# A change to a kernel

A Trainium2 kernel in raw Bass. Each change is traced through the code before it is run; then its result is given, and at the end why.

## The inputs

From the reference program:

~~~python
D_MODEL = 1024
BATCH = 1
SEQ = 512
DEPTH = 2
DEC_BATCH = 8
DEC_SEQ = 4
PAST_LEN = 4096
PAGE_SIZE = 128
MIX_WIDTH = D_MODEL
HEAD_DIM = 64
A_HEADS = 4
A_WIDTH = A_HEADS * HEAD_DIM
A_CHUNK = 128
B_GROUPS = 4
B_WIDTH = MIX_WIDTH // 4
CONV_W = 3
C_HEADS = 8
C_WIDTH = C_HEADS * HEAD_DIM
RET_CHUNK = 128
ROPE_BASE = 10000.0
D_FF = -(-8 * D_MODEL // (3 * 256)) * 256
IN_COLS = 2 * A_WIDTH + 3 * B_WIDTH + 4 * C_WIDTH
EPS = 1e-6
kernel_name = 'hybrid_gmlp_shortconv_retention_step'
_drawn_inputs = setup_inputs
def setup_inputs(seed: int = 0) -> dict:
    key = jax.random.key(seed)
    ks = jax.random.split(key, 24)
    nrm = jax.random.normal
    f32 = jnp.float32
    return {
        'x_prompt': nrm(ks[0], (BATCH, SEQ, D_MODEL), f32),
        'x_sample': nrm(ks[1], (DEC_BATCH, DEC_SEQ, D_MODEL), f32),
        'state_ret': nrm(ks[2], (DEPTH, DEC_BATCH, C_HEADS, HEAD_DIM, HEAD_DIM), f32),
        'state_conv': nrm(ks[3], (DEPTH, DEC_BATCH, CONV_W - 1, B_WIDTH), f32),
        'w_in': nrm(ks[4], (DEPTH, D_MODEL, IN_COLS), f32) * D_MODEL ** -0.5,
        'w_out': nrm(ks[5], (DEPTH, MIX_WIDTH, D_MODEL), f32) * MIX_WIDTH ** -0.5,
        'w_s': nrm(ks[6], (DEPTH, A_HEADS, A_CHUNK, A_CHUNK), f32) * A_CHUNK ** -0.5,
        'b_s': 1.0 + 0.1 * nrm(ks[7], (DEPTH, A_HEADS, A_CHUNK), f32),
        'ln_g': 1.0 + 0.05 * nrm(ks[8], (DEPTH, A_WIDTH), f32),
        'ln_b': 0.02 * nrm(ks[9], (DEPTH, A_WIDTH), f32),
        'conv_w': nrm(ks[10], (DEPTH, CONV_W, B_WIDTH), f32) * CONV_W ** -0.5,
        'g_pre_mix': 1.0 + 0.05 * nrm(ks[11], (DEPTH, D_MODEL), f32),
        'g_post_mix': 1.0 + 0.05 * nrm(ks[12], (DEPTH, D_MODEL), f32),
        'g_pre_ffn': 1.0 + 0.05 * nrm(ks[13], (DEPTH, D_MODEL), f32),
        'g_post_ffn': 1.0 + 0.05 * nrm(ks[14], (DEPTH, D_MODEL), f32),
        'w_gate': nrm(ks[15], (DEPTH, D_MODEL, D_FF), f32) * D_MODEL ** -0.5,
        'w_up': nrm(ks[16], (DEPTH, D_MODEL, D_FF), f32) * D_MODEL ** -0.5,
        'w_down': nrm(ks[17], (DEPTH, D_FF, D_MODEL), f32) * D_FF ** -0.5,
    }
def setup_inputs(seed=0):
    import zlib
    import numpy as np
    out = dict(_drawn_inputs(seed))
    spreads = {}
    factors = {'ln_b': 2.877}
    for name, (base, spread) in spreads.items():
        noise = np.random.default_rng([zlib.crc32(name.encode()), seed]).standard_normal(out[name].shape)
        drawn = base * np.exp(spread * noise) if base else spread * noise
        out[name] = __import__('jax').numpy.asarray(drawn.astype(out[name].dtype))
    for name, factor in factors.items():
        out[name] = (out[name] * factor).astype(out[name].dtype)
    return out
~~~

## The kernel

This version passes the check below. Parts that the changes do not touch are left out, as marked.

~~~python
from contextlib import ExitStack
import numpy as np
import concourse.bass as bass
from concourse import mybir
F32 = mybir.dt.float32
F32R = mybir.dt.float32r
ACT = mybir.ActivationFunctionType
ALU = mybir.AluOpType
P = 128
DEPTH, D, FF = 2, 1024, 2816
SEQ, DB, DS = 512, 8, 4
NS = DB * DS
T = SEQ + NS
H2 = T // 2
CH = 128
NC = SEQ // CH
HEADS, HD, AHEADS = 8, 64, 4
HP = HEADS // 2
# ... lines 19 to 28 left out
DOWN = [(pair, sum(ks[:i]), nk)
        for pair, ks in enumerate(3 * [[4, 4, 4, 4, 4, 2]] + [[2, 2, 2, 2, 4, 4, 4, 2]])
        for i, nk in enumerate(ks)]
# ... lines 32 to 38 left out
TASKS_AFTER = {
    4: ["setup_weights"], 5: ["setup_rows"], 6: ["turn_k0", "turn_k1"], 7: ["turn_k2", "turn_k3"],
    8: ["turn_v0", "turn_v1"], 9: ["turn_v2"], 10: ["turn_v3"], 13: ["scores0"], 14: ["turn_av"],
    15: ["turn_av_s"], 16: ["chunk0"], 17: ["mix_tokens", "norm_o0"], 18: ["chunk1"],
    19: ["mix_tokens_s", "norm_o1"], 20: ["chunk2"], 21: ["norm_o2"], 22: ["chunk3"],
    23: ["attend_s", "norm_o3"], 24: ["norm_o4", "state_s0"], 25: ["state_s1"],
# ... lines 45 to 51 stand in the diff
C_ID, C_BLK, C_CDEC, C_CDECS, C_KDEC, C_KDECS, C_BMASK, C_REP, C_SEL = 0, 128, 256, 260, 264, 272, 280, 288, 320
N_CONST = 576
T_DM, T_DMS, T_COS, T_SIN, T_QD, T_QDS, T_TRIL, T_TRILS = 0, 1024, 1280, 1824, 2368, 2880, 2912, 3040
N_TAB = 3072
def tables():
    f = np.float32
# ... lines 58 to 84 left out
    half = HD // 2
# ... lines 86 to 101 left out
class Signal:
    def __init__(self, sem, per_layer):
        self.sem, self.per, self.n = sem, per_layer, 0
    def at(self, layer, n):
        return layer * self.per + n
VEC_OWN = 37
class Own(Signal):
    def mark(self, ins):
        ins.then_inc(self.sem, 1)
        self.n += 1
        return self.n
def build(nc, x_prompt, x_sample, state_ret, state_conv, w_in, w_out, w_s, b_s, ln_g, ln_b, conv_w,
# ... lines 114 to 116 left out
    with ctx:
        at = [(nc.sbuf_base + 31) // 32 * 32]
# ... lines 119 to 136 left out
        r_post = sb("r_post", [P, 1, T])
        acc = sb("acc", [P, 2, T])
        E = [sb(f"evac{i}", [P, 2, T]) for i in range(2)]
# ... lines 140 to 149 left out
        at[0] = mix0
# ... lines 151 to 188 left out
        at[0] = mix0
        xrow = sb("xrow", [P, NC + 1, D])
        ident = cst[:, C_ID:C_ID + P]
        ps = ctx.enter_context(nc.psum_tensor("ps", [P, 8, 512], F32))
# ... lines 193 to 206 left out
        prm_turned, x_ready = sem("prm_turned"), sem("x_ready")
# ... lines 208 to 222 left out
        y_made = signal("y_made", 2 * 16)
        post_sum = signal("post_sum", 2 * 2)
        post_root = signal("post_root", 2 * 2)
        r_post_made = signal("r_post_made", 2 * 2)
        x_updated = signal("x_updated", 2 * 8)
# ... lines 228 to 251 left out
        vec_own = Own(sem("vec_own"), VEC_OWN)
        block = ctx.enter_context(nc.Block())
        def cols(half):
            return slice(H2 * half, H2 * half + H2)
        def bank_pair(group, half):
            return ps[:, 4 * group + 2 * half:4 * group + 2 * half + 2, 0:H2]
        def load_chunk(eng, c):
# ... lines 259 to 267 stand in the diff
            if pair == 0:
                return acc[:, :, cols(half)]
            e, h = [((1, 0), (0, 0), (1, 1)), ((0, 1), (1, 0), (0, 0))][half][pair - 1]
            return E[e][:, :, cols(h)]
        def alone(eng):
            eng.sem_inc(waits_carried, 1)
        def pair_done(eng, layer, half, done, n, pos, more=0):
            if half == 0:
                eng.wait_ge(done.sem, done.at(layer, n))
            else:
                eng.wait_ge(w_used[pos % RING], USES[pos % RING] * layer + pos // RING + more + 2)
        def over(ap, shape):
            return ap.to_broadcast(shape)
        @block.sync
        def _(sp):
            def load(layer, pos, more, src, nk=4):
                s = pos % RING
                sp.wait_ge(w_used[s], USES[s] * layer + pos // RING + more + 1)
                alone(sp)
                sp.dma_start(w_raw[s][:, 0:nk, :], src).then_inc(w_landed[s], 16)
            def part(w, layer, k0, nk, c0):
                rows = w[bass.ds(layer, 1), P * k0:P * (k0 + nk), bass.ds(c0, 256)]
# ... lines 290 to 294 left out
            with sp.Fori(0, DEPTH) as l:
                for i, c in enumerate(WIN_COLUMNS):
                    for kh in range(2):
                        load(l, 2 * i + kh, 0, part(w_in, l, 4 * kh, 4, 256 * c))
                for n, (c, kh) in enumerate(OUT_ORDER):
                    load(l, OUT0 + n, 0, part(w_out, l, 4 * kh, 4, 256 * c))
                with sp.Fori(0, FT // 2) as j:
                    for i, w in enumerate((w_gate, w_up)):
                        for kh in range(2):
# ... lines 304 to 311 stand in the diff
                part_ = slice(512 * kq, 512 * kq + 512)
                sp.dma_start(dst[:, part_], xrow[0:rows_of(c), c, part_]).then_inc(y_stored.sem, 16)
            sp.wait_ge(y_stored.sem, 16 * 2 * (NC + 1))
        @block.gpsimd
# ... lines 316 to 321 stand in the diff
                alone(pool)
                pool.memset(z_p[:, :, 0:2], 0.0).then_inc(z_zeroed.sem, 1)
                def table_in(dst, src):
                    pool.dma_start(dst, src).then_inc(tables_landed.sem, 16)
                table_in(tab[:], table)
# ... lines 327 to 357 left out
        def _(pe):
            for s in range(RING):
                pe.sem_inc(w_used[s], 1)
            transpose = nc.tensor.transpose
            def unit_half(layer, pos, more, ks, source, group, half, first, last, done=None,
                          tile_ready=lambda k: None, after_two=lambda: None):
                s = pos % RING
                if half == 0:
                    pe.wait_ge(w_hi_made[s], USES[s] * layer + pos // RING + more + 1)
                    pe.wait_ge(w_lo_made[s], USES[s] * layer + pos // RING + more + 1)
                for i, k in enumerate(ks):
# ... lines 369 to 373 left out
                    for ct in range(2):
                        out = ps[:, 4 * group + 2 * half + ct, 0:H2]
                        wh, wl = (w[s][:, i, P * ct:P * ct + P] for w in (w_hi, w_lo))
                        pe.matmul(out, wh, hi[:, cols(half)], start=begins, stop=False)
                        pe.matmul(out, wl, hi[:, cols(half)], start=False, stop=False)
                        mm = pe.matmul(out, wh, lo[:, cols(half)], start=False, stop=ends)
                if half:
                    mm.then_inc(w_used[s], 1)
                elif done is not None:
                    mm.then_inc(done.sem, 1)
            def unit(layer, pos, more, ks, source, group, first, last, done=None, before_half=lambda half: None):
                for half in range(2):
                    before_half(half)
                    unit_half(layer, pos, more, ks, source, group, half, first, last, done)
# ... lines 388 to 397 left out
            def sum_squares(layer, squares, n, sums, bank, half):
                pe.wait_ge(squares.sem, squares.at(layer, n))
                for ct in range(2):
                    mm = pe.matmul(ps[:, bank, 0:H2], ones[:], acc[:, ct, cols(half)],
                                   start=(ct == 0), stop=(ct == 1))
                mm.then_inc(sums.sem, 1)
            def normed_units(layer, norm, pos, dones, out, sum_last=lambda: None):
                for half in range(2):
                    for i in range(4):
                        def h_ready(k):
                            n = 16 * norm + 8 * half + k + 1
                            pe.wait_ge(h_hi_made.sem, h_hi_made.at(layer, n))
                            pe.wait_ge(h_lo_made.sem, h_lo_made.at(layer, n))
                        if half and i == 2:
                            pe.wait_ge(pre_root.sem, pre_root.at(layer, 2 * norm + 1))
                        kh = i % 2
                        unit_half(layer, pos + i, 0, range(4 * kh, 4 * kh + 4), from_h, i // 2, half, kh == 0, kh == 1,
# ... lines 415 to 421 stand in the diff
                pe.wait_ge(pre_root.sem, pre_root.at(layer, 2 * norm + 2))
            pe.wait_ge(eps_set, 2)
            pe.wait_ge(const_landed, 16)
            for c in range(NC + 1):
                if c == NC - 1:
# ... lines 427 to 431 left out
                m = rows_of(c)
                for k in range(KT):
                    tr = transpose(ps[:, 2 * (c % NC) + k // 4, m * (k % 4):m * (k % 4) + m],
                                   xrow[0:m, c, P * k:P * k + P], ident[0:m, 0:m])
                tr.then_inc(turned_in, 1)
                if c == 1:
                    pe.wait_ge(prm_landed, 16 * 5)
                    transpose(ps[:, 7, 0:DEPTH * NPRM], prow[:],
                              ident[0:DEPTH * NPRM, 0:DEPTH * NPRM]).then_inc(prm_turned, 1)
            with pe.Fori(0, DEPTH) as l:
                task = [0]
                def task_done(ins):
                    ins.then_inc(mix_pe.sem, 1)
# ... lines 445 to 447 left out
                def setup_weights():
# ... lines 449 to 452 left out
                    for h in range(AHEADS):
                        tr = transpose(ps[:, 4, P * h:P * h + P], ws_in[:, h, :], ident)
                    task_done(tr)
                def setup_rows():
                    after(spatial_made, 1)
                    for hp in range(2):
                        pe.matmul(ps[:, 7, CH * hp:CH * hp + CH], cst[0:AHEADS, C_SEL + P * hp:C_SEL + P * hp + P],
                                  bs_row[:], start=True, stop=True)
                        transpose(ps[:, 7, 256 + 2 * DB * hp:256 + 2 * DB * (hp + 1)],
                                  sc_in[:, P * hp:P * hp + P], ident[0:2 * DB, 0:2 * DB])
                    first = ws_t[0:DS, :, 0:DS].rearrange("p h (o t) -> p h o t", o=1)
                    task_done(pe.matmul(ps[0:NS, 6, 0:AHEADS * NS].rearrange("p (h b t) -> p h b t", h=AHEADS, t=DS),
                                        cst[0:DS, C_REP:C_REP + NS], over(first, [DS, AHEADS, DB, DS]),
                                        start=True, stop=True))
                def turn(src, bank, dst_c, rows_bank, free):
                    free()
                    for c in range(NC):
                        transpose(ps[:, bank, P * c:P * c + P], src[:, P * c:P * c + P], ident)
                    task_done(transpose(ps[0:NS, rows_bank, dst_c:dst_c + P], src[:, SEQ:T], ident))
# ... lines 472 to 484 left out
                def turn_av():
# ... lines 486 to 488 left out
                    for c in range(NC):
                        for ct in range(2):
                            tr = transpose(ps[:, 6 + c // 2, 256 * (c % 2) + P * ct:256 * (c % 2) + P * ct + P],
                                           E[AV % 2][:, ct, P * c:P * c + P], ident)
                    task_done(tr)
                def turn_av_s():
                    after(probs_made, 1)
                    for ct in range(2):
                        tr = transpose(ps[0:NS, 4, P * ct:P * ct + P], E[AV % 2][:, ct, SEQ:T], ident)
# ... lines 498 to 542 left out
                def attend_s():
# ... lines 544 to 558 left out
                    for ct in range(2):
                        tr = transpose(ps[0:2 + 2 * DB, 5, P * ct:P * ct + P], z_last[:, ct, :], ident)
# ... lines 561 to 630 left out
                for n, (pair, kh) in enumerate(OUT_ORDER):
                    def before(half, pair=pair, kh=kh):
                        if kh == 0:
                            pe.wait_ge(y_made.sem, y_made.at(l, 2 * (2 * pair + half) + 2))
# ... lines 635 to 647 left out
                def post_sums(norm, half):
                    sum_squares(l, post_acc, 6 * norm + 5 + half, post_sum, 2 + half, half)
                for half in range(2):
                    pe.wait_ge(y_made.sem, y_made.at(l, 2 * (6 + half) + 2))
# ... lines 652 to 656 left out
                def ffn_pair(j):
                    for i, (done, out) in enumerate(((gate_done, gate_out), (up_done, up_out))):
                        for kh in range(2):
# ... lines 660 to 662 left out
                            unit(l, FFN0 + 2 * i + kh, j, range(4 * kh, 4 * kh + 4), from_h, i,
                                 kh == 0, kh == 1, done if kh else None, before)
# ... lines 665 to 669 left out
                def down_half(n, half, after_two=lambda: None):
                    pair, k0, nk = DOWN[n]
                    g = pair % 2
                    if k0 == 0:
                        pe.wait_ge(y_made.sem, y_made.at(l, 16 + 2 * (2 * pair + half) + 2))
# ... lines 675 to 681 left out
                              wide_done if ends else None, after_two=after_two)
                for n in range(N_DOWN - DOWN_TAIL):
                    for half in range(2):
                        down_half(n, half)
                for half in range(2):
                    for n in range(N_DOWN - DOWN_TAIL, N_DOWN):
# ... lines 688 to 704 stand in the diff
            load_chunk(act, 0)
            for i, g in enumerate((g_pre_mix, g_post_mix, g_pre_ffn, g_post_ffn)):
                act.dma_start(prow[8 * DEPTH * i:8 * DEPTH * (i + 1), :],
                              g.rearrange("l (t p) -> (l t) p", p=P)).then_inc(prm_landed, 16)
            act.dma_start(prow[DEPTH * CONV:, :],
                          conv_w.rearrange("l w (t p) -> (l w t) p", p=P)).then_inc(prm_landed, 16)
            load_chunk(act, 2)
            act.sem_inc(y_made.sem, 8)
            def split(layer, pos, more=0, nk=4):
                s = pos % RING
                act.wait_ge(w_landed[s], (USES[s] * layer + pos // RING + more + 1) * 16)
                act.activation(w_hi[s][:, 0:nk, :], w_raw[s][:, 0:nk, :], ACT.Copy).then_inc(w_hi_made[s], 1)
            for c in range(NC + 1):
                act.wait_ge(turned_in, c + 1)
                m = rows_of(c)
# ... lines 720 to 723 left out
            with act.Fori(0, DEPTH) as l:
                def after(signal, n):
                    act.wait_ge(signal.sem, signal.at(l, n))
                def pre_half(norm, gain, half, updated, splits):
                    for pair in range(4):
                        updated(pair)
                        for ct in range(2):
                            k = 2 * pair + ct
                            act.activation(h_hi[:, k, cols(half)], x[:, k, cols(half)], ACT.Copy,
                                           scale=prm[:, gain + k:gain + k + 1]).then_inc(h_hi_made.sem, 1)
                        for pos in splits.get(pair, []) if half == 0 else []:
                            split(l, pos)
                        if half and pair >= 2:
                            act.wait_ge(pre_acc.sem, pre_acc.at(l, 6 * norm + pair - 1))
                        act.activation(square_room(half, pair), x[:, 2 * pair:2 * pair + 2, cols(half)],
                                       ACT.Square).then_inc(pre_sq.sem, 1)
                def root_table():
                    act.activation(spare[:], eps[:], ACT.Sqrt)
                def pre_root_half(norm, half):
                    act.wait_ge(pre_sum.sem, pre_sum.at(l, 2 * norm + half + 1))
                    act.activation(r_pre[:, 0, cols(half)], ps[:, 6 - 6 * half, 0:H2], ACT.Sqrt,
                                   bias=eps[:, 0:1], scale=1.0 / D).then_inc(pre_root.sem, 1)
                def post_half(norm, pair, gain, pos, half):
                    group = pair % 2
                    pair_done(act, l, half, wide_done, 4 * norm + pair + 1, pos)
                    if pair == 0 and norm and half == 0:
                        after(f_lo_made, 22)
                    if pair >= 2:
                        act.wait_ge(post_acc.sem, post_acc.at(l, 6 * norm + 2 * (pair - 2) + half + 1))
                    squares = acc if pair == 0 else E[0]
                    act.activation(squares[:, :, cols(half)], bank_pair(group, half), ACT.Square)\
                       .then_inc(post_sq.sem, 1)
                    for ct in range(2):
                        k = 2 * pair + ct
                        act.activation(y[:, k, cols(half)], ps[:, 4 * group + 2 * half + ct, 0:H2], ACT.Copy,
                                       scale=prm[:, gain + k:gain + k + 1]).then_inc(y_made.sem, 1)
                def post_root_half(norm, half):
                    act.wait_ge(post_sum.sem, post_sum.at(l, 2 * norm + half + 1))
                    act.activation(r_post[:, 0, cols(half)], ps[:, 2 + half, 0:H2], ACT.Sqrt,
                                   bias=eps[:, 0:1], scale=1.0 / D).then_inc(post_root.sem, 1)
                split(l, 0)
# ... lines 765 to 772 stand in the diff
                        act.wait_ge(roped.sem, roped.at(l, n))
                    for qd_ in range(4):
                        to = 32 * (qd_ ^ 1)
                        ins = act.activation(acc[to:to + 32], E[pair % 2][32 * qd_:32 * qd_ + 32], ACT.Copy)
                    ins.then_inc(swapped.sem, 1)
# ... lines 778 to 784 left out
                def o_out(c):
                    after(mix_pe, TASK[f"chunk{c}" if c < NC else "attend_s"])
                    if c == NC:
                        o = ps[0:HD, 6, 0:HEADS * NS].rearrange("p (q e i) -> p q e i", q=HP, e=2)
                        after(o_normed, c - 1)
                        for e in range(2):
                            squares = rn[HD * e:HD * e + HD, 0].rearrange("p q i -> p (q i)")[:, 0:HP * NS]
                            ins = act.activation(squares.rearrange("p (q i) -> p q i", q=HP), o[:, :, e], ACT.Square)
                        ins.then_inc(o_squared.sem, 1)
                        after(q_decayed, c)
                        for e in range(2):
                            ins = act.activation(qo[HD * e:HD * e + HD, :, SEQ:T], o[:, :, e], ACT.Copy)
                        ins.then_inc(o_made.sem, 1)
# ... lines 798 to 816 left out
                for u in range(2, N_WIN):
                    if u == 2:
                        pre_root_half(0, 0)
                    split(l, u + LEAD)
# ... lines 821 to 841 left out
                    if u == 21:
                        after(z_made, 1)
                        act.activation(z_last[:, :, 0:2], z_p[:, :, SEQ:SEQ + 2], ACT.Copy)
                        for ct in range(2):
                            ins = act.activation(z_last[:, ct, 2:].rearrange("p (b w) -> p b w", w=2),
                                                 z_s[:, ct, :, DS:DS + 2], ACT.Copy)
                        ins.then_inc(z_last_made.sem, 1)
# ... lines 849 to 862 left out
                for n in range(N_WOUT):
                    split(l, OUT0 + n + LEAD)
                    if n in OUT_LAST:
                        for half in range(2):
                            post_half(0, OUT_LAST[n], G_POST_MIX, OUT0 + n, half)
                            if n == N_WOUT - 1 and half == 0:
                                post_root_half(0, 0)
                for half in range(2):
# ... lines 871 to 877 stand in the diff
                        pre_root_half(1, 0)
                    else:
                        split(l, FFN0 + 2, j)
                        split(l, FFN0 + 3, j)
                    if first:
                        split(l, FFN0 + 4, j)
                        split(l, FFN0 + 5, j)
                        pre_root_half(1, 1)
                    for half in range(2):
                        act.wait_ge(gate_out.sem, gate_out.at(l, j * 2 + half + 1 + 2))
                        act.activation(E[1][:, :, cols(half)], E[0][:, :, cols(half)], ACT.Silu)\
                           .then_inc(silu_made.sem, 1)
                    if not first:
                        split(l, FFN0 + 4, j)
                        split(l, FFN0 + 5, j)
                    for half in range(2):
                        act.wait_ge(f_made.sem, f_made.at(l, j * 2 + half + 1))
                        act.activation(f_hi[:, bass.ds(j * 2, 2), cols(half)], acc[:, :, cols(half)], ACT.Copy)\
# ... lines 896 to 901 left out
                for n, (pair, k0, nk) in enumerate(DOWN):
                    if n + LEAD < N_DOWN:
                        split(l, DOWN0 + n + LEAD, nk=DOWN[n + LEAD][2])
# ... lines 905 to 909 left out
            act.wait_ge(stored.sem, stored.at(DEPTH, 0))
            for n in BY_SCALAR:
                rows_out(act, n, lambda dst, src: act.activation(dst, src, ACT.Copy), final_out)
        @block.vector
        def _(vec):
            vec.sem_inc(gate_out.sem, 2)
            vec.sem_inc(up_out.sem, 2)
            def split(layer, pos, more=0, nk=4):
                s = pos % RING
                vec.wait_ge(w_hi_made[s], USES[s] * layer + pos // RING + more + 1)
                vec.tensor_tensor(w_lo[s][:, 0:nk, :], w_raw[s][:, 0:nk, :], w_hi[s][:, 0:nk, :], ALU.subtract)\
                   .then_inc(w_lo_made[s], 1)
            for c in range(NC + 1):
                vec.wait_ge(turned_in, c + 1)
                m = rows_of(c)
                vec.tensor_copy(x[:, 4:8, P * c:P * c + m],
                                ps[:, 2 * (c % NC) + 1, 0:4 * m].rearrange("p (k t) -> p k t", k=4))\
                   .then_inc(turned_in_low, 1)
                if c == 1:
# ... lines 929 to 936 stand in the diff
                    vec.wait_ge(signal.sem, signal.at(l, n))
                def then(ins):
                    after(vec_own, vec_own.mark(ins))
                def low_tiles(norm, gain, half, pair):
                    for k in (2 * pair, 2 * pair + 1):
                        vec.wait_ge(h_hi_made.sem, h_hi_made.at(l, 16 * norm + 8 * half + k + 1))
                        vec.scalar_tensor_tensor(h_lo[:, k, cols(half)], x[:, k, cols(half)],
                                                 prm[:, gain + k:gain + k + 1], h_hi[:, k, cols(half)],
                                                 ALU.mult, ALU.subtract).then_inc(h_lo_made.sem, 1)
                def add_squares(norm, half):
                    for pair in range(1, 4):
                        n = 6 * norm + 3 * half + pair
                        vec.wait_ge(pre_sq.sem, pre_sq.at(l, 8 * norm + 4 * half + pair + 1))
                        if pair > 1:
                            vec.wait_ge(pre_acc.sem, pre_acc.at(l, n - 1))
                        vec.tensor_tensor(acc[:, :, cols(half)], acc[:, :, cols(half)],
                                          square_room(half, pair), ALU.add).then_inc(pre_acc.sem, 1)
                def recip_pre(norm, half):
                    vec.wait_ge(pre_root.sem, pre_root.at(l, 2 * norm + half + 1))
                    vec.reciprocal(r_pre[:, 0, cols(half)], r_pre[:, 0, cols(half)]).then_inc(r_pre_made.sem, 1)
                    vec.wait_ge(r_pre_made.sem, r_pre_made.at(l, 2 * norm + half + 1))
                def scaled_out(dst, group, half, out, done, n, pos, more=0):
                    pair_done(vec, l, half, done, n, pos, more)
                    vec.tensor_tensor(dst[:, :, cols(half)], bank_pair(group, half),
                                      over(r_pre[:, :, cols(half)], [P, 2, H2]), ALU.mult).then_inc(out.sem, 1)
                def post_add(norm, pair, half):
                    n = 6 * norm + 2 * (pair - 1) + half
                    vec.wait_ge(post_sq.sem, post_sq.at(l, 8 * norm + 2 * pair + half + 1))
                    if pair > 1:
# ... lines 966 to 981 stand in the diff
                taps = prm_all[:, DEPTH * CONV:].rearrange("p (l n) -> p l n", l=DEPTH)
# ... lines 983 to 994 stand in the diff
                    sin = over(tab[:, T_SIN:T_SIN + T].rearrange("p (o t) -> p o t", o=1), [P, 2, T])
                    out = dst[:, hp:hp + 2, :]
                    vec.tensor_tensor(out, E[pair % 2][:], cos, ALU.mult)
                    vec.wait_ge(swapped.sem, swapped.at(l, n + 1))
                    then(vec.tensor_tensor(acc[:], acc[:], sin, ALU.mult))
                    vec.tensor_tensor(out, out, acc[:], ALU.add).then_inc(roped.sem, 1)
                def k_tok_out(hp):
                    after(mix_pe, TASK[f"turn_k{hp}"])
                    kdec = cst[:, C_KDEC + 2 * hp:C_KDEC + 2 * hp + 2]
                    for e in range(2):
                        ins = vec.tensor_scalar(
                            k_tok[:, 0:NC, P * hp + HD * e:P * hp + HD * e + HD],
                            ps[:, 4 + hp % 2, :].rearrange("p (c f) -> p c f", c=NC)[:, :, HD * e:HD * e + HD],
                            kdec[:, e:e + 1], None, ALU.mult)
                    ins.then_inc(k_tok_made.sem, 1)
                    if hp == HP - 1:
                        vec.tensor_tensor(
                            k_tok[0:NS, NC, :].rearrange("p (h d) -> p h d", h=HEADS),
                            ps[0:NS, 6, :].rearrange("p (h d) -> p h d", h=HEADS),
                            over(cst[0:NS, C_KDECS:C_KDECS + HEADS].rearrange("p (h o) -> p h o", o=1),
                                 [NS, HEADS, HD]), ALU.mult).then_inc(k_tok_made.sem, 1)
                def probs_out(c):
                    after(mix_pe, TASK[f"chunk{c - 1}" if c else "scores0"])
                    vec.tensor_tensor(probs[:, c % 2].rearrange("p h i -> p (h i)"),
                                           ps[:, 4:6, :].rearrange("p b i -> p (b i)"),
                                           tab[:, T_DM:T_DM + 1024], ALU.mult).then_inc(probs_made.sem, 1)
                def q_decay(c):
                    qdec = tab[:, T_QD:T_QD + HP * CH].rearrange("p (q i) -> p q i", q=HP)
                    vec.tensor_tensor(qd[:], qo[:, :, P * c:P * c + P], qdec, ALU.mult).then_inc(q_decayed.sem, 1)
                def state_out(c):
# ... lines 1025 to 1028 left out
                    dec = over(cst[:, C_CDEC:C_CDEC + HP].rearrange("p (q o) -> p q o", o=1), [P, HP, HD])
                    then(vec.tensor_tensor(st_p[:], st_p[:], dec, ALU.mult))
                    vec.tensor_tensor(st_p[:], st_p[:], upd, ALU.add).then_inc(state_made.sem, 1)
                def o_norm(c):
# ... lines 1033 to 1036 left out
                    then(vec.reciprocal(r, r))
                    vec.tensor_tensor(oo, oo, r.rearrange("p (q i) -> p q i", q=HP), ALU.mult)\
                       .then_inc(o_normed.sem, 1)
                def norm_stats(chunks, src, m, n):
                    for c in chunks:
                        ins = vec.bn_stats(bn[0:m, c, :], src(c))
                    n_own = vec_own.mark(ins)
                    after(vec_own, n_own)
                    alone(vec)
                    for c in chunks:
                        ins = vec.bn_aggr(mv[0:m, c, :], bn[0:m, c, :])
                    ins.then_inc(ln_stats.sem, 1)
                def norm_rows(chunks, src, m, n):
# ... lines 1050 to 1052 left out
                    for c in chunks:
                        ins = vec.tensor_scalar(vn[0:m, c, :], src(c), mv[0:m, c, 0:1], rstd[0:m, c:c + 1],
                                                ALU.subtract, ALU.mult)
                    ins.then_inc(vn_read.sem, 1)
# ... lines 1057 to 1063 left out
                for u in range(2, N_WIN):
# ... lines 1065 to 1092 left out
                    if u == 4:
# ... lines 1094 to 1096 left out
                        vec.tensor_tensor(ws_t[:], ps[:, 4, :].rearrange("p (h i) -> p h i", h=AHEADS),
                                          over(tab[:, T_TRIL:T_TRIL + P].rearrange("p (o i) -> p o i", o=1),
                                               [P, AHEADS, CH]), ALU.mult).then_inc(spatial_made.sem, 1)
                        vec.tensor_copy(ln[:].rearrange("p a c -> p (a c)"), ps[:, 5, :])
                    if u == 5:
# ... lines 1102 to 1107 left out
                        vec.tensor_tensor(ws_s[:], ps[0:NS, 6, 0:NS * AHEADS].rearrange("p (h i) -> p h i", h=AHEADS),
                                          over(tab[0:NS, T_TRILS:T_TRILS + NS].rearrange("p (o i) -> p o i", o=1),
                                               [NS, AHEADS, NS]), ALU.mult).then_inc(setup_read.sem, 1)
# ... lines 1111 to 1134 left out
                    if u == 17:
                        after(mix_pe, TASK["mix_tokens"])
                        mixed = ps[:, 4:6, :].rearrange("p h (c i) -> p h c i", c=NC)
                        for hp in range(2):
                            ins = vec.tensor_tensor(E[1][:, hp, 0:SEQ].rearrange("p (c i) -> p c i", c=NC),
                                                    mixed[:, hp], over(bs[:, hp:hp + 1, :], [P, NC, CH]), ALU.add)
                        ins.then_inc(mixed_read.sem, 1)
                        after(mixed_read, 1)
                        vec.tensor_tensor(a_u[:, :, 0:SEQ], a_u[:, :, 0:SEQ], E[1][:, :, 0:SEQ], ALU.mult).then_inc(a_made.sem, 1)
                    if u == 19:
                        after(mix_pe, TASK["mix_tokens_s"])
                        for hp in range(2):
                            ins = vec.tensor_tensor(E[0][:, hp, 0:NS].rearrange("p (b t) -> p b t", t=DS),
                                                    ps[:, 4, NS * hp:NS * hp + NS].rearrange("p (b t) -> p b t", t=DS),
                                                    over(bs[:, hp:hp + 1, 0:DS], [P, DB, DS]), ALU.add)
                        ins.then_inc(mixed_read.sem, 1)
                        after(mixed_read, 2)
                        vec.tensor_tensor(a_u[:, :, SEQ:T], a_u[:, :, SEQ:T], E[0][:, :, 0:NS], ALU.mult).then_inc(a_made.sem, 1)
                    if u == 21:
                        zi = [E[BC % 2], E[BX % 2]]
                        vec.tensor_tensor(z_p[:, :, 2:], zi[0][:, :, 0:SEQ], zi[1][:, :, 0:SEQ], ALU.mult)
                        for ct in range(2):
                            ins = vec.tensor_tensor(z_s[:, ct, :, 2:],
                                                    zi[0][:, ct, SEQ:T].rearrange("p (b t) -> p b t", t=DS),
                                                    zi[1][:, ct, SEQ:T].rearrange("p (b t) -> p b t", t=DS), ALU.mult)
                        ins.then_inc(z_made.sem, 1)
                        after(z_made, 1)
                        out = E[BC % 2]
                        for tap in range(3):
                            for ct in range(2):
# ... lines 1165 to 1168 left out
                                for o, z in pairs:
                                    if tap == 0:
                                        ins = vec.tensor_scalar(o, z, w, None, ALU.mult)
                                    else:
                                        ins = vec.scalar_tensor_tensor(o, z, w, o, ALU.mult, ALU.add)
                            then(ins)
                        vec.tensor_tensor(b_b[:], b_b[:], out[:], ALU.mult).then_inc(b_made.sem, 1)
                        after(ab_hi_made, 1)
                        vec.tensor_tensor(a_lo[:], a_u[:], ab_hi[:, 0:2, :], ALU.subtract).then_inc(ab_lo_made.sem, 1)
                        for hp in range(HP):
                            qdec = tab[:, T_QDS + 2 * DS * hp:T_QDS + 2 * DS * (hp + 1)]
                            q = qo[:, hp, SEQ:T].rearrange("p (o b t) -> p o b t", o=1, t=DS)
                            ins = vec.tensor_tensor(qds[:, hp], over(q, [P, 2, DB, DS]),
                                                    over(qdec.rearrange("p (e o t) -> p e o t", e=2, o=1), [P, 2, DB, DS]),
                                                    ALU.mult)
                        ins.then_inc(q_decayed.sem, 1)
                    if u == 22:
                        after(mix_pe, TASK["chunk3"])
                        state_out(3)
                        vec.tensor_tensor(probs_s[:].rearrange("p (e q) i -> p e (q i)", e=2), ps[0:NS, 4:6, 0:HP * NS],
                                          tab[0:NS, T_DMS:T_DMS + 256].rearrange("p (e r) -> p e r", e=2), ALU.mult).then_inc(probs_made.sem, 1)
                    def expand(r):
                        for i in range(4):
# ... lines 1192 to 1194 left out
                            ins = vec.tensor_tensor(vexp[:, i], over(v, [NS, DB, HD]), over(m, [NS, DB, HD]), ALU.mult)
                        ins.then_inc(values_spread.sem, 1)
                    def state_s_out(r, banks):
                        for i, hp in enumerate((2 * r, 2 * r + 1)):
                            ins = vec.scalar_tensor_tensor(
                                st_s[:, hp].rearrange("p b e -> p (b e)"), st_s[:, hp].rearrange("p b e -> p (b e)"),
                                cst[:, C_CDECS + hp:C_CDECS + hp + 1], ps[:, banks[i], 0:512], ALU.mult, ALU.add)
                            ins.then_inc(sample_state.sem, 1)
# ... lines 1203 to 1216 left out
                for i in range(2):
                    after(silu_g, i + 1)
                    oo = qo[:, 2 * i:2 * i + 2, :]
                    vec.tensor_tensor(oo, oo, sg[:, 2 * i:2 * i + 2, :], ALU.mult).then_inc(c_made.sem, 1)
# ... lines 1221 to 1223 left out
                                      c_hi[:, 2 * i:2 * i + 2, :], ALU.subtract).then_inc(c_lo_made.sem, 1)
                for n in range(N_WOUT):
                    split(l, OUT0 + n + LEAD)
                    if OUT_LAST.get(n, 0) in (1, 2):
                        for half in range(2):
                            post_add(0, OUT_LAST[n], half)
# ... lines 1230 to 1238 stand in the diff
                            split(l, FFN0 + 2)
                    low_tiles(1, G_PRE_FFN, half, 3)
                    if half == 0:
                        post_add(0, 3, 1)
                        split(l, FFN0 + 3)
                    add_squares(1, half)
                def ffn_pair(j, first):
                    if first:
                        recip_pre(1, 0)
                        scaled_out(E[0], 0, 0, gate_out, gate_done, j + 1, FFN0 + 1, j)
                        split(l, FFN0 + 4, j)
                        split(l, FFN0 + 5, j)
                        recip_pre(1, 1)
                        scaled_out(E[0], 0, 1, gate_out, gate_done, j + 1, FFN0 + 1, j)
                    else:
                        split(l, FFN0 + 2, j)
                        split(l, FFN0 + 3, j)
                        for half in range(2):
                            scaled_out(E[0], 0, half, gate_out, gate_done, j + 1, FFN0 + 1, j)
                        split(l, FFN0 + 4, j)
                        split(l, FFN0 + 5, j)
                    for half in range(2):
# ... lines 1261 to 1263 left out
                        vec.tensor_tensor(acc[:, :, cols(half)], acc[:, :, cols(half)], E[1][:, :, cols(half)],
                                          ALU.mult).then_inc(f_made.sem, 1)
                    for half in range(2):
                        vec.wait_ge(f_hi_made.sem, f_hi_made.at(l, j * 2 + half + 1))
                        vec.tensor_tensor(f_lo[:, bass.ds(j * 2, 2), cols(half)], acc[:, :, cols(half)],
                                          f_hi[:, bass.ds(j * 2, 2), cols(half)], ALU.subtract)\
                           .then_inc(f_lo_made.sem, 1)
                after(stored, stored.per)
                ffn_pair(0, True)
                with vec.Fori(1, FT // 2) as j:
                    ffn_pair(j, False)
                for n, (pair, k0, nk) in enumerate(DOWN):
# ... lines 1276 to 1294 stand in the diff
_INS = ["x_prompt", "x_sample", "state_ret", "state_conv", "w_in", "w_out", "w_s", "b_s", "ln_g", "ln_b", "conv_w",
        "g_pre_mix", "g_post_mix", "g_pre_ffn", "g_post_ffn", "w_gate", "w_up", "w_down"]
_OUTS = [(1, SEQ, D), (DB, DS, D), (DEPTH, 1, HEADS, HD, HD), (DEPTH, DB, HEADS, HD, HD),
         (DEPTH, 1, 2, BW), (DEPTH, DB, 2, BW), (DEPTH, DB, DS, AHEADS, HD)]
def kernel(**inputs):
# ... lines 1300 to 1308 left out
    for i, shape in enumerate(_OUTS):
# ... lines 1310 to 1313 left out
~~~

## The check

Each version is built for the chip and then run in the instruction-level simulator with its race detector on. The run must end, and the outputs must be finite and agree with the reference within bounds. A version can fail by a data race, a semaphore race, a deadlock, NaN or inf, wrong values, a read of memory that it has not written, or a refusal by the build. The simulator fills memory that was never written with NaN and refuses most reads of bytes that still belong to an earlier tile.

## Change 1, to the kernel above

~~~diff
--- before.py
+++ after.py
@@ -45,7 +45,8 @@
 }
 TASK = {name: n + 1 for n, name in enumerate(t for ts in TASKS_AFTER.values() for t in ts)}
 OUT_ORDER = [(0, 0), (1, 0), (0, 1), (1, 1), (2, 0), (2, 1), (3, 0), (3, 1)]
-BY_SCALAR, BY_VECTOR = [0, 1, 2, 3, 4, 6, 8], [5, 7, 9]
+OUTPUTS = [(0, 0), (0, 1), (1, 0), (1, 1), (2, 0), (3, 0), (NC, 0), (2, 1), (3, 1), (NC, 1)]
+BY_SCALAR, BY_VECTOR = [0, 1, 2, 3, 4, 5, 6, 8], [7, 9]
 OUT_LAST = {2: 0, 3: 1, 5: 2, 7: 3}
 G_PRE_MIX, G_POST_MIX, G_PRE_FFN, G_POST_FFN, CONV = 0, 8, 16, 24, 32
 NPRM = 38
@@ -259,9 +260,11 @@
             src = x_prompt[0, P * c:P * c + P, :] if c < NC else x_sample.rearrange("b t d -> (b t) d")
             eng.dma_start(xrow[0:rows_of(c), c, :], src).then_inc(x_landed[c], 16)
         def rows_out(eng, n, copy, done):
-            c, kq = n // 2, n % 2
+            c, kq = OUTPUTS[n]
             eng.wait_ge(final_turned, n + 1)
-            copy(xrow[0:rows_of(c), c, 512 * kq:512 * kq + 512], ps[0:rows_of(c), n % 8, :]).then_inc(done, 1)
+            copy(xrow[0:rows_of(c), c, 512 * kq:512 * kq + 512], ps[0:rows_of(c), output_bank(n), :]).then_inc(done, 1)
+        def output_bank(n):
+            return [0, 1, 4, 5, 2, 3, 6, 7][n % 8]
         def rows_of(c):
             return P if c < NC else NS
         def square_room(half, pair):
@@ -304,8 +307,7 @@
                             load(l, FFN0 + 2 * i + kh, j, part(w, l, 4 * kh, 4, j * 256))
                 for n, (c, k0, nk) in enumerate(DOWN):
                     load(l, DOWN0 + n, 0, part(w_down, l, k0, nk, 256 * c), nk)
-            for n in range(2 * (NC + 1)):
-                c, kq = n // 2, n % 2
+            for n, (c, kq) in enumerate(OUTPUTS):
                 order, done = (BY_SCALAR, final_out) if n in BY_SCALAR else (BY_VECTOR, final_out_vec)
                 sp.wait_ge(done, order.index(n) + 1)
                 dst = y_prompt[0, P * c:P * c + P, :] if c < NC else y_sample.rearrange("b t d -> (b t) d")
@@ -316,6 +318,8 @@
         def _(pool):
             pool.memset(ones[:], 1.0).then_inc(eps_set, 1)
             pool.memset(eps[:], EPS).then_inc(eps_set, 1)
+            pool.memset(r_post[:, 0, cols(1)], 1.0).then_inc(post_root.sem, 1)
+            pool.memset(y[:, :, cols(1)], 0.0).then_inc(post_root.sem, 1)
             with pool.Fori(0, DEPTH) as l:
                 one = bass.ds(l, 1)
                 pool.wait_ge(mix_free, l + 1)
@@ -415,7 +419,7 @@
                                   dones[i // 2] if kh else None, h_ready if i < 2 else (lambda k: None))
                         if half == 0 and i == 1:
                             sum_last()
-                        if half == 0 and i == 2:
+                        if (half, i) == ((0, 2) if norm else (1, 0)):
                             sum_squares(layer, pre_acc, 6 * norm + 3, pre_sum, 6, 0)
                 pe.wait_ge(*out)
                 sum_squares(layer, pre_acc, 6 * norm + 6, pre_sum, 0, 1)
@@ -688,17 +692,16 @@
                         down_half(n, half, (lambda: post_sums(1, 0)) if half and n == N_DOWN - DOWN_TAIL
                                   else (lambda: None))
                 post_sums(1, 1)
-            for n in range(2 * (NC + 1)):
-                c, kq = n // 2, n % 2
-                if n in (0, 4):
-                    pe.wait_ge(x_updated.sem, x_updated.at(DEPTH, 0) - (4 if n == 0 else 0))
-                if n == 2:
-                    pe.wait_ge(r_post_made.sem, r_post_made.at(DEPTH, 0))
+            for n, (c, kq) in enumerate(OUTPUTS):
+                if n == 0:
+                    pe.wait_ge(x_updated.sem, x_updated.at(DEPTH, 0))
+                if n in (4, 7):
+                    pe.wait_ge(x_updated.sem, x_updated.at(DEPTH, 2 if n == 4 else 4))
                 if n >= 8:
                     pe.wait_ge(final_out, n - 7)
                 m = rows_of(c)
                 for k in range(4):
-                    tr = transpose(ps[0:m, n % 8, P * k:P * k + P], x[:, 4 * kq + k, P * c:P * c + m], ident)
+                    tr = transpose(ps[0:m, output_bank(n), P * k:P * k + P], x[:, 4 * kq + k, P * c:P * c + m], ident)
                 tr.then_inc(final_turned, 1)
         @block.scalar
         def _(act):
@@ -765,8 +768,11 @@
                 act.wait_ge(prm_ready.sem, prm_ready.at(l, 1))
                 act.wait_ge(eps_set, 2)
                 for half in range(2):
-                    act.wait_ge(x_ready, 2 * l + half + 1)
-                    pre_half(0, G_PRE_MIX, half, lambda pair: None, {1: [1], 2: [2], 3: [3]})
+                    if half == 0:
+                        act.wait_ge(x_ready, l + 1)
+                    pre_half(0, G_PRE_MIX, half,
+                             (lambda pair: act.wait_ge(x_updated.sem, x_updated.at(l, pair + 1))) if half
+                             else (lambda pair: None), {1: [1], 2: [2], 3: [3]})
                 def swap(pair, n):
                     act.wait_ge(win_out.sem, win_out.at(l, 2 * pair + 2))
                     if n:
@@ -871,7 +877,7 @@
                     if half:
                         post_root_half(0, 1)
                     pre_half(1, G_PRE_FFN, half,
-                             lambda pair: act.wait_ge(x_updated.sem, x_updated.at(l, 4 * half + pair + 1)),
+                             lambda pair: act.wait_ge(x_updated.sem, x_updated.at(l, 4 + 4 * half + pair + 1)),
                              {2: [FFN0 + 2], 3: [FFN0 + 3]})
                 def ffn_pair(j, first):
                     if first:
@@ -929,8 +935,19 @@
                     vec.wait_ge(prm_turned, 1)
                     vec.tensor_copy(prm_all[:], ps[:, 7, 0:DEPTH * NPRM]).then_inc(prm_turned, 1)
             vec.wait_ge(turned_in_low, NC + 1)
-            vec.sem_inc(x_ready, 2)
+            vec.sem_inc(x_ready, 1)
             vec.sem_inc(mix_free, 1)
+            def recip_post(layer, n, y_tiles, half):
+                vec.wait_ge(post_root.sem, post_root.at(layer, n) + 2)
+                vec.reciprocal(r_post[:, 0, cols(half)], r_post[:, 0, cols(half)]).then_inc(r_post_made.sem, 1)
+                vec.wait_ge(r_post_made.sem, r_post_made.at(layer, n + 1))
+                vec.wait_ge(y_made.sem, y_made.at(layer, y_tiles) + 8)
+            def update(layer, half, pair):
+                yy = y[:, 2 * pair:2 * pair + 2, cols(half)]
+                xx = x[:, 2 * pair:2 * pair + 2, cols(half)]
+                ins = vec.tensor_tensor(yy, yy, over(r_post[:, :, cols(half)], [P, 2, H2]), ALU.mult)
+                vec.wait_ge(vec_own.sem, vec_own.at(layer, vec_own.mark(ins)))
+                vec.tensor_tensor(xx, xx, yy, ALU.add).then_inc(x_updated.sem, 1)
             with vec.Fori(0, DEPTH) as l:
                 vec_own.n = 0
                 def after(signal, n):
@@ -966,16 +983,6 @@
                         vec.wait_ge(post_acc.sem, post_acc.at(l, n - 1))
                     vec.tensor_tensor(acc[:, :, cols(half)], acc[:, :, cols(half)], E[0][:, :, cols(half)],
                                       ALU.add).then_inc(post_acc.sem, 1)
-                def recip_post(norm, half):
-                    vec.wait_ge(post_root.sem, post_root.at(l, 2 * norm + half + 1))
-                    vec.reciprocal(r_post[:, 0, cols(half)], r_post[:, 0, cols(half)]).then_inc(r_post_made.sem, 1)
-                    vec.wait_ge(r_post_made.sem, r_post_made.at(l, 2 * norm + half + 1))
-                    vec.wait_ge(y_made.sem, y_made.at(l, 16 * norm + 14 + 2 * half) + 8)
-                def update(half, pair):
-                    yy = y[:, 2 * pair:2 * pair + 2, cols(half)]
-                    xx = x[:, 2 * pair:2 * pair + 2, cols(half)]
-                    then(vec.tensor_tensor(yy, yy, over(r_post[:, :, cols(half)], [P, 2, H2]), ALU.mult))
-                    vec.tensor_tensor(xx, xx, yy, ALU.add).then_inc(x_updated.sem, 1)
                 vec.wait_ge(prm_turned, 2)
                 gains = prm_all[:, 0:DEPTH * CONV].rearrange("p (i l t) -> p i l t", i=4, l=DEPTH)
                 vec.tensor_copy(prm[:, 0:CONV].rearrange("p (i o t) -> p i o t", i=4, o=1), gains[:, :, bass.ds(l, 1), :])
@@ -983,12 +990,19 @@
                 vec.tensor_copy(prm[:, CONV:NPRM].rearrange("p (o n) -> p o n", o=1), taps[:, bass.ds(l, 1), :])\
                    .then_inc(prm_ready.sem, 1)
                 split(l, 0)
-                for half in range(2):
-                    for pair in range(4):
-                        low_tiles(0, G_PRE_MIX, half, pair)
-                        if half == 0 and pair:
-                            split(l, pair)
-                    add_squares(0, half)
+                for pair in range(4):
+                    low_tiles(0, G_PRE_MIX, 0, pair)
+                    if pair:
+                        split(l, pair)
+                recip_post(l, 0, 0, 1)
+                for pair in range(4):
+                    update(l, 1, pair)
+                    if pair == 1:
+                        add_squares(0, 0)
+                    if pair:
+                        low_tiles(0, G_PRE_MIX, 1, pair - 1)
+                low_tiles(0, G_PRE_MIX, 1, 3)
+                add_squares(0, 1)
                 def rope(pair, n, dst):
                     hp = 2 * (n % 2)
                     cos = over(tab[:, T_COS:T_COS + T].rearrange("p (o t) -> p o t", o=1), [P, 2, T])
@@ -1230,9 +1244,9 @@
                 for half in range(2):
                     if half == 0:
                         post_add(0, 3, 0)
-                    recip_post(0, half)
+                    recip_post(l, 1 + half, 14 + 2 * half, half)
                     for pair in range(4):
-                        update(half, pair)
+                        update(l, half, pair)
                         if pair:
                             low_tiles(1, G_PRE_FFN, half, pair - 1)
                         if half == 0 and pair == 3:
@@ -1276,19 +1290,22 @@
                     if n + LEAD < N_DOWN:
                         split(l, DOWN0 + n + LEAD, nk=DOWN[n + LEAD][2])
                     if k0 + nk == FT:
-                        for half in range(2):
-                            if pair and (pair, half) != (3, 1):
-                                post_add(1, pair, half)
-                            if pair == 3:
-                                recip_post(1, half)
-                                for q in range(4):
-                                    update(half, q)
-                                    if (half, q) == (0, 1):
-                                        post_add(1, 3, 1)
-                                vec.wait_ge(x_updated.sem, x_updated.at(l, 8 + 4 * half + 4))
-                                vec.sem_inc(x_ready, 1)
+                        for half in range(2) if pair in (1, 2) else ():
+                            post_add(1, pair, half)
+                post_add(1, 3, 0)
+                recip_post(l, 3, 30, 0)
+                for pair in range(4):
+                    update(l, 0, pair)
+                    if pair == 1:
+                        post_add(1, 3, 1)
+                vec.wait_ge(x_updated.sem, x_updated.at(l, 16))
+                vec.sem_inc(x_ready, 1)
                 vec.sem_inc(mix_free, 1)
                 assert vec_own.n == vec_own.per, vec_own.n
+            vec_own.n = 0
+            recip_post(DEPTH, 0, 0, 1)
+            for pair in range(4):
+                update(DEPTH, 1, pair)
             vec.wait_ge(stored.sem, stored.at(DEPTH, 0))
             for n in BY_VECTOR:
                 rows_out(vec, n, vec.tensor_copy, final_out_vec)
~~~

### Trace

1. The diff, hunk by hunk.
 - `OUTPUTS`, `BY_SCALAR`, `BY_VECTOR`: a new order of the ten final output pieces.
 - `rows_out`, `output_bank`: pieces use PSUM banks 0,1,4,5,2,3,6,7,0,1.
 - sync stores: iterate over `OUTPUTS`.
 - pool: memsets of `r_post` and `y` for `cols(1)`, each incrementing `post_root`.
 - `normed_units`: for norm 0, the half 0 `sum_squares` (bank 6) moves to (half 1, i 0).
 - PE tail: waits on `x_updated` at n = 0, 4, 7; the `r_post_made` wait goes.
 - scalar: `x_ready` is now one per layer; pre-mix half 1 waits on `x_updated` 1..4; the FFN offset becomes 4.
 - vector: `recip_post` and `update` are hoisted. The post-FFN update of half 1 moves from the layer end to the next layer's start, with a final copy after the loop.

2. Counts. `x_updated` per layer is 4 deferred + 8 after norm 0 + 4 after norm 1 = 16, equal to `signal("x_updated", 2 * 8)`. The scalar waits 1..4 and 5..12 and the vector wait at 16 fit. `vec_own` gets 16 marks from `update`, as before, so the assert at 37 holds. After the loop `vec_own.n = 0`, and `at(DEPTH, 1)` is 75, the next value.

3. `post_root`: pool gives 2, and scalar gives 4 per layer. The waits are 2, 3, 4, 5, then 6 at layer 1, and 10 after the loop. Can a scalar increment meet the first wait, at 2? `post_root_half(0, 0)` needs `post_sum`, which needs a `post_add` that vector issues after that wait. No. `r_post_made` goes 1..4 per layer, then 9. `y_made` at layer 0 needs 0 + 8, supplied by `act.sem_inc(y_made.sem, 8)`.

4. Layer 0 values: `y` half 1 is 0.0 and `r_post` half 1 is 1.0, so the first update adds zero. Both memsets precede the read through `post_root` >= 2. The x tiles 0 to 3 come from scalar's lines, partly left out. Vector reaches the update only after `h_hi_made` 8, from later scalar instructions on a queue the Trainium skill calls strict FIFO. The placement of `y` is left out, so aliasing of `y` cannot be judged.

5. Deadlock at the layer start? Scalar half 0 needs `x_ready` and `prm_ready`, and no `x_updated`. Vector runs low tiles for half 0, updates pairs 0 and 1, then `add_squares(0, 0)`, which needs `pre_sq` 4 from half 0. Scalar half 1 pair 2 needs `x_updated` 3 and `pre_acc` 1, both supplied in order. PE at (1, 0) needs half 1 tiles 0..3, then sums into bank 6. Bank 6 is next written at (1, 2), behind `pre_root`. Closed.

6. Final pieces. n 0..3 are chunks 0 and 1, columns 0..255, inside half 0 (0..271); the wait for 32 covers them. Chunk 2 straddles; n 4..6 need tiles 0..3 and wait for 34; n 7..9 wait for 36. Banks 2 and 3 held the post sums, and vector passed `post_root` 10 before update 33. Banks 6 and 7 held pair 3 half 1, covered by `y_made` in the deferred `recip_post`. n 8 reuses bank 0 after `final_out` 1 (piece 0); n 9 reuses bank 1 after `final_out` 2 (piece 1). Closed.

7. What did the removed half 1 block order besides x? Its `recip_post(1, 1)` waited for `y_made` 32 + 8 and for the fourth `post_root`. Vector now passes those only in the next layer, after `prm` is rewritten and after `mix_free`. Each thing released at the layer boundary needs a check.

8. `mix_free`: pool may refill buffers that share space with the FFN ones. Has PE finished? `post_add(1, 3, 1)` waits for `post_sq` 16, whose Square followed scalar's `pair_done` for half 1, that is, PE's last down matmul. Matmuls complete in program order. Closed for PE's reads.

9. `prm`: the first vector instructions of layer 1 are `vec.wait_ge(prm_turned, 2)`, long satisfied, and `vec.tensor_copy(prm[:, 0:CONV]..., gains[:, :, bass.ds(l, 1), :])`. This overwrites columns 0..31, including `G_POST_FFN` at 24..31. Who still reads them? In `post_half` scalar issues the Square with `post_sq`, and only afterwards two `ACT.Copy` activations into `y[:, k, cols(half)]` with `scale=prm[:, gain + k:gain + k + 1]`. For pair 3 half 1, k is 6 and 7: `prm` columns 30 and 31.

10. Does any wait order those two reads before vector's copy? Vector's waits at the end of layer 0 are:
 - `post_add(1, 3, 0)`: `post_sq` 15 and `post_acc`.
 - `recip_post(l, 3, 30, 0)`: `post_root` 5, and `y_made` 38. The 38 covers pair 3 half 0; half 1 brings it to 40.
 - `post_add(1, 3, 1)`: `post_sq` 16, raised by the Square in front of the two copies.
 - `vec_own`, `r_post_made` and `x_updated` 16: vector's own.
 None needs `y_made` 39 or 40. Vector then raises `x_ready` and `mix_free` and enters layer 1.

11. Could `post_root` 5 imply the copies? Only if scalar issued `post_root_half(1, 0)` after the whole half 1 `post_half`. That call site is left out. The printed parts point the other way: for norm 0 it comes straight after half 0's `post_half`, and PE issues `post_sums(1, 0)` inside half 1's tail through `after_two`, so that its root can run while half 1 is still computed. The former `y_made` wait of 38 for half 0, with `post_add(1, 3, 1)` inside the half 0 updates, fits that too.

12. Does another route close it? `split(l, 0)` in layer 1 waits for scalar's next-layer `w_hi_made`, which follows the copies, but it is issued after the `prm` copy. `recip_post(l, 0, 0, 1)` waits for `y_made` 40, later still. Before the change, the half 1 `recip_post` waited for 40 ahead of the `prm` write. That edge is gone. The Trainium skill says engines run independently and order only through semaphores, so scalar's read of `prm` columns 30 and 31 and vector's write to them have no order.

13. Weighing: counts, banks and the final order close. The finding is the `prm` overwrite at the start of layer 1 against the last two `y` copies of layer 0. With the two half 0 updates still on vector, timing may often give right numbers, so wrong values are less sure than the report of the race. The call site left out in step 11 is the remaining doubt, along with the placement of `y`. The forecast is a data race on `prm`.

Verdict before the run: it fails with a data race (chance of passing: 12 in 100).

### Result

The version failed with a data race.

~~~text
RaceCondition: Single-core race (core 0)
WRITE(prm_52) without proper synchronization with prior op READ(prm_52) which is Activation instruction #313, but this WRITE is only synchronized with Activation instructions through #312.
Prior Instruction I-5459 : ACT Activation out=[dt.float32@y_64_set+3536:[[4352, 128], [1, 272]]] in=[dt.float32@ps_set+3072:[[4096, 128], [1, 272]], 0, dt.float32@prm_52_set+30:[[38, 128], [1, 1]], 0] func=ActivationFunctionType.Copy  update:S[y_made]++1
Current Instruction I-5507 : DVE TensorCopy out=[dt.float32@prm_52_set:[[38, 128], [1, 32]]] in=[dt.float32@prm_all_51_set:R[DVE_tmp_5512][[76, 128], [16, 4], [1, 8]]] 
~~~

## Trying a fix

Steps 9 and 10 found this fault: the WRITE is vector's layer 1 copy into prm columns 0..31, the READ at prm_52_set+30 is scalar's k = 6 y copy, instruction #313. The repair supplies y_made 40 before that write, also covering k = 7.

~~~diff
--- before.py
+++ after.py
@@ -985,4 +985,5 @@
                                       ALU.add).then_inc(post_acc.sem, 1)
                 vec.wait_ge(prm_turned, 2)
+                vec.wait_ge(y_made.sem, y_made.at(l, 0) + 8)
                 gains = prm_all[:, 0:DEPTH * CONV].rearrange("p (i l t) -> p i l t", i=4, l=DEPTH)
                 vec.tensor_copy(prm[:, 0:CONV].rearrange("p (i o t) -> p i o t", i=4, o=1), gains[:, :, bass.ds(l, 1), :])
~~~

The new wait asks for 8 at layer 0, which scalar supplies before its loop, and 40 at layer 1, raised by the last y copy. Those copies do not need the new prm, and x_ready and mix_free are already raised, so no cycle appears. No count changes. The remaining risk is a hidden race on memory whose placement is left out, such as a buffer refilled after mix_free. Chance of passing: 83 in 100.

The patched version passed the check.

The run confirms the cure for the built program, though it was not run on a chip. The wait adds only the missing order: at layer 0 it needs only the 8 that scalar raises before its loop, and at layer 1 the 40 follows both copies. The deferral stays. Vector gives up rewriting `prm` beside those copies. A wait for `y_made` 40 before vector raises `x_ready` at the end of layer 0 would also do, but would hold back `x_ready` and `mix_free`.

## Why change 1 failed

A write must be ordered, by a semaphore wait or a chain of them, after every earlier read of the same bytes by another engine, and a count raised ahead of a reader does not by itself cover it. The rule comes from the code and the message. Before the change, the half 1 `recip_post` held that wait ahead of the rewrite.

The Trainium skill calls unsynchronised access by independent engines a real hazard, so a chip could scale by layer 1 gains; whether timing would expose it is not run.

The trace in hindsight. Steps 9 and 10 decided the case and hold.

Step 11 rested on a left-out call site of `post_root_half(1, 0)`. The result settles what mattered: vector's waits, `post_root` 5 among them, did not cover the copy in the message. Step 4's doubt on the placement of `y` rested on left-out lines too; the patched version passes with the same placement. The message names only the column 30 read; the column 31 one follows from the code.

To carry over. When an update is deferred across a loop boundary, list what its removed waits ordered beyond its own data, such as a per-layer parameter buffer that the next trip rewrites.
